# A change to a kernel

A Trainium2 kernel in raw Bass for eight cores. Each change is traced through the code before it is run; then its result is given, and at the end why.

## The inputs

From the reference program:

~~~python
D_MODEL = 1024
BATCH = 1
SEQ = 1024
DEPTH = 1
DEC_BATCH = 8
DEC_SEQ = 1
PAST_LEN = 2048
PAGE_SIZE = 128
SSM_EXPAND = 2
D_INNER = SSM_EXPAND * D_MODEL
SSM_HEAD_DIM = 64
SSM_HEADS = D_INNER // SSM_HEAD_DIM
SSM_GROUPS = 4
SSM_HPG = SSM_HEADS // SSM_GROUPS
D_STATE = 128
CONV_W = 4
CONV_DIM = D_INNER + 2 * SSM_GROUPS * D_STATE
SSD_CHUNK = 128
SB_HEAD_DIM = 64
SB_HEADS = D_MODEL // SB_HEAD_DIM
SB_KV_HEADS = 4
SB_REP = SB_HEADS // SB_KV_HEADS
SB_Q_BLOCK = 128
SB_SCALE = SB_HEAD_DIM ** -0.5
SB_BIAS_INIT = -7.0
D_FF = 4 * D_MODEL
DEEPNORM_ALPHA = (2.0 * DEPTH) ** 0.25
DEEPNORM_BETA = (8.0 * DEPTH) ** -0.25
LN_EPS = 1e-5
RMS_EPS = 1e-5
IN_SIZES = (D_INNER, CONV_DIM, SSM_HEADS, SB_HEADS * SB_HEAD_DIM,
            SB_KV_HEADS * SB_HEAD_DIM, SB_KV_HEADS * SB_HEAD_DIM, 2 * D_MODEL)
IN_DIM = sum(IN_SIZES)
IN_SPLITS = tuple(int(s) for s in np.cumsum(IN_SIZES)[:-1])
kernel_name = "hybrid_ssd_stickbreak_deepnorm_step"
~~~

The reference program's inputs, by name, type and shape, before any split over the cores:

~~~text
x_prompt: float32 [1, 1024, 1024]
x_sample: float32 [8, 1, 1024]
cache_k: float32 [1, 160, 128, 4, 64]
cache_v: float32 [1, 160, 128, 4, 64]
state_ssm: float32 [1, 8, 32, 64, 128]
state_conv: float32 [1, 8, 3, 3072]
page_table: int32 [8, 16]
w_in: float32 [1, 1024, 8736]
conv_w: float32 [1, 4, 3072]
conv_b: float32 [1, 3072]
dt_bias: float32 [1, 32]
a_log: float32 [1, 32]
d_skip: float32 [1, 32]
ssm_norm_w: float32 [1, 2048]
w_ssm_br: float32 [1, 2048, 1024]
w_attn_br: float32 [1, 1024, 1024]
sb_logit_bias: float32 [1, 16]
w_out: float32 [1, 1024, 1024]
ln1_g: float32 [1, 1024]
ln1_b: float32 [1, 1024]
w_up: float32 [1, 1024, 4096]
w_down: float32 [1, 4096, 1024]
ln2_g: float32 [1, 1024]
ln2_b: float32 [1, 1024]
~~~

## The kernel

This version passes the check below. Parts that the changes do not touch are left out, as marked.

~~~python
from contextlib import ExitStack
import numpy as np
import concourse.bass as bass
from concourse import mybir
F32 = mybir.dt.float32
F32R = mybir.dt.float32r
I32 = mybir.dt.int32
ACT = mybir.ActivationFunctionType
ALU = mybir.AluOpType
AX_X = mybir.AxisListType.X
NCORES = 8
D = 1024
SEQ = 1024
NDEC = 8
KT = D // 128
OWN = SEQ // NCORES
OWN0 = SEQ - OWN
NT = SEQ + 2
W = OWN + 1
NCH = SEQ // 128
HALF = NCH // 2
D_INNER = 2048
XT = D_INNER // 128
HEADS = 32
GROUPS = 4
CONV_DIM = D_INNER + 2 * GROUPS * 128
CT = CONV_DIM // 128
# ... lines 28 to 39 left out
NPIECE = NT // 3
PIECES = [(n * NPIECE, (n + 1) * NPIECE) for n in range(3)]
RAWLEN = 3 + SEQ + 4
ACCLEN = RAWLEN - 3
CW = 4 + W
RAWC = 3 + OWN + 4
ACCC = RAWC - 3
NTAIL = 7
U_DT = 0
U_B = U_DT + 1
U_Q = U_B + GROUPS
U_K = U_Q + KT
U_V = U_K + 2
U_C = U_V + 2
U_SLOT = U_C + GROUPS
U_GATE = U_SLOT + 2 * XT
# ... lines 56 to 58 left out
U_UP = U_OUT + KT
U_DOWN = U_UP + UPT
N_UNIT = U_DOWN + 4 * KT
SPLIT = ([U_DT] + [U_B + n for n in range(GROUPS)] + [U_K, U_K + 1, U_V, U_V + 1]
# ... lines 63 to 68 stand in the diff
OBANKS = 5
CENTRE = ((0, 1), (1, 2), (2, 4), (4, 6), (6, 8))
C_ID, C_TRI, C_KEEP, C_FAR, C_ONE, C_LIVE, C_ROW = 0, 128, 256, 384, 512, 640, 650
C_SEL, C_SELJ, C_LATER, C_FOLD, C_END = 651, 779, 795, 923, 939
def build(nc):
    def din(name, shape, dt=F32):
        return nc.dram_tensor(name, shape, dt, kind="ExternalInput").ap()
# ... lines 76 to 81 stand in the diff
    convp_in = din("convp", [128, CT, 8])
    headp_in = din("headp", [HEADS, 2])
    colp_in = din("colp", [128, 3 * 16 + 4 * KT])
    sbd_in = din("sbd", [128, 1])
    pages_in = din("pages", [128, PAGES], I32)
    cache_k = din("cache_k", [N_POOL * 128, 256])
    cache_v = din("cache_v", [N_POOL * 128, 256])
    h0_in = din("h0", [128, XT, 128])
    y_out = dout("y", [128, KT, W])
    kv_out = dout("kv", [128, 4, W])
    hl_out = dout("hl", [XT, 128, 128])
    tail_out = dout("tail", [128, CT, NTAIL])
    hd_out = dout("hd", [128, XT, 128])
    cum_scr = nc.dram_tensor("cum_scr", [HEADS, OWN], F32, kind="Internal").ap()
    with ExitStack() as ctx:
# ... lines 97 to 103 left out
        xh = sb("xh", [128, KT, NT], F32R)
        xl = sb("xl", [128, KT, NT], F32R)
        late = nc.alloc_sbuf_tensor_at("late", [128, 2 * KT * NT], F32, offset=x_at)
        xo = sb("xo", [128, KT, CW])
# ... lines 108 to 130 left out
        raw = sb("raw", [128, RAWLEN + 1])
# ... lines 132 to 140 left out
        tail = sb("tail_sb", [128, CT, NTAIL])
        y1 = sb("y1", [128, 2, W])
        sqacc = sb("sqacc", [128, W])
        t2 = sb("t2", [128, W])
        small = sb("small", [128, 64])
        PS = ctx.enter_context(nc.psum_tensor("PS", [128, 8, 512], F32))
# ... lines 147 to 169 left out
        CE = cut(big, 1024, 2, 2, 128)
# ... lines 171 to 195 left out
        s_w = [sem(f"s_w{n}") for n in range(RING + MORE)]
        s_cst, s_convp, s_par = sem("s_cst"), sem("s_convp"), sem("s_par")
        s_own, s_xo = sem("s_own"), sem("s_xo")
        s_xh, s_xl, s_wh, s_wl = sem("s_xh"), sem("s_xl"), sem("s_wh"), sem("s_wl")
        s_ptab, s_pidx = sem("s_ptab"), sem("s_pidx")
        s_kpg, s_vpg = sem("s_kpg"), sem("s_vpg")
        s_cumw, s_out = sem("s_cumw"), sem("s_out")
        s_h0in, s_hdo = [sem(f"s_h0in{n}") for n in range(4)], [sem(f"s_hdo{n}") for n in range(4)]
        s_kh, s_kl, s_qh, s_ql = sem("s_kh"), sem("s_kl"), sem("s_qh"), sem("s_ql")
        s_cumr = [sem("s_cumr0"), sem("s_cumr1")]
        s_hlo = sem("s_hlo")
        s_unit = sem("s_unit")
        s_raw, s_conv, s_silu, s_tail = sem("s_raw"), sem("s_conv"), sem("s_silu"), sem("s_tail")
        s_rawc, s_convc, s_siluc = sem("s_rawc"), sem("s_convc"), sem("s_siluc")
        s_init = sem("s_init")
# ... lines 211 to 216 left out
        s_wdT, s_wdc, s_od, s_odc = sem("s_wdT"), sem("s_wdc"), sem("s_od"), sem("s_odc")
        s_vtr, s_vtok = sem("s_vtr"), sem("s_vtok")
        s_cb, s_cbm, s_diag, s_bc, s_bcc = sem("s_cb"), sem("s_cbm"), sem("s_diag"), sem("s_bc"), sem("s_bcc")
# ... lines 220 to 225 left out
        s_xtr, s_xw, s_st, s_hl, s_hl1 = sem("s_xtr"), sem("s_xw"), sem("s_st"), sem("s_hl"), sem("s_hl1")
        s_y, s_y1, s_pd, s_ydm, s_yd, s_h = sem("s_y"), sem("s_y1"), sem("s_pd"), sem("s_ydm"), sem("s_yd"), sem("s_h")
# ... lines 228 to 235 left out
        place, loads, before = [], [], []
        for u in range(N_UNIT):
            n = (u - U_GATE) % len(s_w)
            further = u >= U_GATE and n >= RING
            at = n if further else (U_GATE + n if u >= U_GATE else u) % RING
# ... lines 241 to 244 left out
        def tile_at(u):
            return ring[:, place[u]] if place[u] < RING else more[place[u] - RING]
# ... lines 247 to 259 left out
        def _(sp):
            def load(u):
                old = before[u]
                if old in SPLIT and place[u] < RING:
                    sp.wait_ge(s_wl, SPLIT.index(old) + 1)
# ... lines 265 to 274 stand in the diff
            sp.dma_start(convp[:, :, :], convp_in).then_inc(s_convp, 16)
            load(2)
# ... lines 277 to 285 stand in the diff
                    sp.dma_start(kv_out[:, 2:4, :], vT[:, :, OWN0:OWN0 + W]).then_inc(s_out, 16)
            sp.wait_ge(s_tail, CT)
            sp.dma_start(tail_out, tail[:, :, :]).then_inc(s_out, 16)
            for lo in range(0, KT, 2):
                hi = lo + 2
                sp.wait_ge(*normed(1, hi - 2))
                sp.wait_ge(*normed(1, hi - 1))
                sp.dma_start(y_out[:, lo:hi, :], res[:, lo:hi, :]).then_inc(s_out, 16)
            sp.wait_ge(s_out, 16 * 7)
            for n in range(4):
                sp.wait_ge(s_hdo[n], 16 * (XT // 4))
            sp.wait_ge(s_hlo, 16 * XT)
        @block.tensor
        def _(pe):
            mm, tr = nc.tensor.matmul, nc.tensor.transpose
            def passes(out, place, k, hi, lo, start, stop):
                w_hi, w_lo = wh[:, place, k, :], wl[:, place, k, :]
# ... lines 303 to 319 stand in the diff
                        op.then_inc(s_unit, 1)
                    for f in between:
                        f(i)
# ... lines 323 to 325 left out
            def own_tokens(u, out, before=0):
                w = weights(u)
                for k in range(KT):
                    op = mm(out, w[:, k, :], xo[:, k, 4 - before:CW], start=(k == 0), stop=(k == KT - 1))
                op.then_inc(s_unit, 1)
            def turn_tokens(src, b0):
# ... lines 332 to 345 stand in the diff
            pe.wait_ge(s_raw, 1)
            all_tokens(U_B + 2, 3)
            turn_b(1)
            pe.wait_ge(s_raw, 2)
            all_tokens(U_B + 3, 0)
            turn_b(2)
            pe.wait_ge(s_raw, 3)
            pe.wait_ge(s_xo, 16)
# ... lines 354 to 359 left out
            def turn_dt():
# ... lines 361 to 364 left out
                tr(PS[:, 6, 256:288], dtr[:, OWN0:SEQ], ident[0:HEADS, 0:HEADS])
                tr(PS[:, 6, 288:320], dtu[:, 0:OWN], ident[0:HEADS, 0:HEADS])
                for n in range(2):
                    op = mm(PS[:, 6, 320 + 16 * n:336 + 16 * n], sel, dtl[:, 16 * n:16 * n + 16], start=True, stop=True)
# ... lines 369 to 401 left out
            mm(PS[:, 7, 0:1], later, ld[:, 0:1], start=True, stop=True).then_inc(s_later, 1)
# ... lines 403 to 417 left out
            for n in range(GROUPS):
                if n == 3:
                    pe.wait_ge(s_rawc, 1)
                own_tokens(U_C + n, PS[:, n % 3, 0:CW], 4)
                if n == 0:
                    pe.wait_ge(s_odv, 1)
                    for c in range(2):
                        op = mm(PS[:, 7, 256 + 16 * c:272 + 16 * c], odv[:, 128 * c:128 * c + 128], fold, start=True, stop=True)
                    op.then_inc(s_odt, 1)
            pe.wait_ge(s_odc, 4)
            turn_tokens(vT[:, 0, :], 6).then_inc(s_vtr, 1)
            Y, PV, SIN, SOWN = (PS[:, 7, 128 * n:128 * n + 128] for n in range(4))
            def out_y(t):
                pe.wait_ge(s_M, t + 1)
                pe.wait_ge(s_CE, t + 1)
                pe.wait_ge(s_hl, t + 1)
                if t:
                    pe.wait_ge(s_y1, t)
                y = [PS[64 * h:64 * h + 64, 7, 0:128] for h in range(2)]
                for h in range(2):
                    mm(y[h], xdt[:, t % 2, 64 * h:64 * h + 64], M[:, t % 2, h, :], start=True, stop=False)
                for h in range(2):
                    op = mm(y[h], hst[:, t % 2, 64 * h:64 * h + 64], CE[:, t % 2, h, :], start=False, stop=True)
                op.then_inc(s_y, 1)
            def turn_weights(t):
                pe.wait_ge(s_we, t + 1)
                turn_tokens(zb, 5).then_inc(s_wtr, 1)
            def attend(t):
                n, half = t // 2, 1 - t % 2
                pe.wait_ge(s_wtc, t + 1)
                if t:
                    pe.wait_ge(s_y1, t)
                else:
                    pe.wait_ge(s_cbm, 1)
                for kb in range(HALF):
                    for k in range(2):
                        kv = 2 * (n // 4) + k
                        op = mm(PS[64 * k:64 * k + 64, 7, 128:256], vtok[:, HALF * half + kb, 64 * kv:64 * kv + 64],
                                wts[:, 512 * k + 128 * kb:512 * k + 128 * kb + 128], start=(kb == 0), stop=(kb == HALF - 1))
                op.then_inc(s_pv, 1)
            def scores(t):
                n, half = t // 2, 1 - t % 2
                if t:
                    pe.wait_ge(s_ab, t)
                else:
                    pe.wait_ge(s_vtok, 2)
                pe.wait_ge(s_ql, n + 1)
                pe.wait_ge(s_kl, n // 4 + 1)
                keys = slice(512 * half, 512 * half + 512)
                for i, (a, b) in enumerate(((0, 0), (0, 1), (1, 0))):
                    for k in range(2):
                        rows = slice(64 * k, 64 * k + 64)
                        op = mm(PS[:, 3 + k, :], qsplit[rows, a, :], ksplit[rows, b, keys], start=(i == 0), stop=(i == 2))
                op.then_inc(s_sc, 1)
            def turn_x(t):
                pe.wait_ge(s_silu, GROUPS + t + 1)
                pe.wait_ge(s_wtc, t + 1)
                turn_tokens(xs, 5).then_inc(s_xtr, 1)
            def state(t):
                g = t // (XT // GROUPS)
                pe.wait_ge(s_xw, 2 * t + 2)
                pe.wait_ge(s_pvc, t + 1)
                for c in range(NCH):
                    op = mm(SIN if c < NCH - 1 else SOWN, btok[:, c, 128 * g:128 * g + 128], xw[:, 128 * c:128 * c + 128],
                            start=(c in (0, NCH - 1)), stop=(c >= NCH - 2))
                op.then_inc(s_st, 1)
            def slot_zero_b0():
                turn_tokens(vT[:, 1, :], 3).then_inc(s_vtr, 1)
            def slot_zero_b1():
                pe.wait_ge(s_siluc, GROUPS)
                pe.wait_ge(s_vtok, 1)
                for g in range(GROUPS):
                    op = mm(PS[:, 7, 128 * g:128 * g + 128], bown[:, g, 0:OWN], cown[:, g, 0:OWN], start=True, stop=True)
# ... lines 491 to 493 left out
                for n in range(2 * GROUPS):
                    op = mm(PS[:, 5 + n // 4, 128 * (n % 4):128 * (n % 4) + 128], ones, diag[:, n, :], start=True, stop=True)
                op.then_inc(s_bc, 1)
            for t in range(XT):
                u = U_SLOT + 2 * t
                if t == 0:
                    pe.wait_ge(s_kv, 4)
                elif t == 1:
                    pe.wait_ge(s_bcc, 1)
                else:
# ... lines 504 to 523 stand in the diff
                else:
                    pe.wait_ge(s_rawc, GROUPS)
                all_tokens(u + 1, 0, [between])
                if t:
                    state(t - 1)
            def out_units(o, us, src, ready=None):
                if o >= OBANKS:
                    pe.wait_ge(*evacuated(o - OBANKS))
                for n, u in enumerate(us):
                    w = weights(u)
                    for k in range(KT):
# ... lines 535 to 537 left out
                        op = mm(PS[:, o % OBANKS, 0:W], w[:, k, :], src[:, i, :], start=(i == 0),
                                stop=(i == KT * len(us) - 1))
                    op.then_inc(s_unit, 1)
            last = XT - 1
            for n in range(2 * KT):
                if n == 0:
                    pe.wait_ge(s_raw, GROUPS + XT)
                if n == 3:
                    pe.wait_ge(s_ab, XT)
                out_units(O_GATE + n, [U_GATE + n], xo[:, :, 4:CW])
                if n == 1:
                    out_y(last - 1)
                    pe.wait_ge(s_xw, 2 * last)
                    turn_weights(last)
                if n == 3:
                    attend(last)
                    turn_x(last)
                if n == 6:
                    state(last)
                if n == 9:
                    out_y(last)
            pe.wait_ge(s_pvc, XT)
            for n in range(KT):
                out_units(O_ATT + n, [U_ATT + n], aT)
                if n == 3:
                    pe.wait_ge(s_h, 4 * XT)
                    mm(PS[:, 6, 0:W], ones, sqacc[:, :], start=True, stop=True).then_inc(s_rms, 1)
            for n in range(KT):
                out_units(O_SSM + n, [U_SSM + 2 * n, U_SSM + 2 * n + 1], hT)
            def mean(l, o):
                pe.wait_ge(s_acc, 5 * l + 5)
                mm(PS[:, 6, 0:W], ones, racc, start=True, stop=False)
                for n in (KT - 2, KT - 1):
                    pe.wait_ge(*evacuated(o + n))
                    op = mm(PS[:, 6, 0:W], ones, res[:, n, :], start=False, stop=(n == KT - 1))
                op.then_inc(s_mean, 1)
            def variance(l):
                for c, (lo, hi) in enumerate(CENTRE):
                    pe.wait_ge(s_sqs, len(CENTRE) * l + c + 1)
                    for n in range(lo, hi):
                        op = mm(PS[:, 7, 0:W], ones, sqs[:, n, :], start=(n == 0), stop=(n == KT - 1))
# ... lines 579 to 594 left out
        def _(act):
            def fn(out, in_, f, **kw):
                return nc.scalar.activation(out, in_, f, **kw)
            def split_w(u):
                i = SPLIT.index(u)
                act.wait_ge(*loaded(u))
                if i >= SETS:
                    act.wait_ge(s_unit, SPLIT[i - SETS] + 1)
                nc.scalar.copy(wh[:, i % SETS], tile_at(u)).then_inc(s_wh, 1)
            def split_x(k):
                act.wait_ge(s_x[k], 16)
                nc.scalar.copy(xh[:, k, :], xin[k]).then_inc(s_xh, 1)
            def keep_raw(i, ct, b0):
                if i:
                    act.wait_ge(s_conv, 4 * i)
                    act.wait_ge(s_tail, i if i <= GROUPS else i + GROUPS)
                nc.scalar.copy(raw[:, 3:3 + 2 * NPIECE].rearrange("p (a b) -> p a b", a=2), PS[:, b0:b0 + 2, 0:NPIECE])
                nc.scalar.copy(raw[:, 3 + 2 * NPIECE:3 + SEQ], PS[:, b0 + 2, 0:SEQ - 2 * NPIECE])
                nc.scalar.copy(raw[:, 3 + SEQ:6 + SEQ], convp[:, ct, 5:8])
                nc.scalar.copy(raw[:, RAWLEN - 1:RAWLEN], PS[:, b0 + 2, SEQ - 2 * NPIECE:SEQ + 1 - 2 * NPIECE]).then_inc(s_raw, 1)
            def conv_silu(i, own):
                act.wait_ge(s_conv, 4 * i + 4)
                fn(own[:, 0:OWN], xs[:, OWN0:SEQ], ACT.Silu)
                fn(own[:, OWN:OWN + 1], xs[:, ACCLEN - 1:ACCLEN], ACT.Silu).then_inc(s_own, 1)
                act.wait_ge(s_own, i + 1)
                fn(xs[:, :], xs[:, :], ACT.Silu).then_inc(s_silu, 1)
            def keep_all(n, dst, b0):
                act.wait_ge(s_unit, U_K + n + 1)
                nc.scalar.copy(dst.rearrange("p (a b) -> p a b", a=3), PS[:, b0:b0 + 3, 0:NPIECE]).then_inc(s_kv, 1)
            act.wait_ge(s_w[0], 16)
# ... lines 625 to 633 stand in the diff
            split_w(U_B + 1)
            act.wait_ge(s_unit, U_B + 1)
            keep_raw(0, 16, 3)
            split_w(U_B + 2)
# ... lines 638 to 642 left out
            act.wait_ge(s_unit, U_B + 2)
            keep_raw(1, 17, 0)
            split_w(U_B + 3)
# ... lines 646 to 652 left out
            act.wait_ge(s_unit, U_B + 3)
            keep_raw(2, 18, 3)
            act.wait_ge(s_dt, 11)
            fn(dte[:, 0:OWN0], dtv[:, 1:OWN0 + 1], ACT.Exp).then_inc(s_dta, 1)
            fn(dte[:, OWN0:SEQ], dtu[:, 0:OWN], ACT.Exp, bias=dtu[:, OWN - 1:OWN], scale=-1.0).then_inc(s_dta, 1)
            fn(dtl[:, SEQ:SEQ + 1], dtl[:, SEQ:SEQ + 1], ACT.Exp).then_inc(s_dta, 1)
            conv_silu(2, bown[:, 2, :])
            act.wait_ge(s_unit, U_B + 4)
            keep_raw(3, 19, 0)
            def keep_q(n):
                act.wait_ge(s_unit, U_Q + n + 1)
                nc.scalar.copy(qT[:, n, :], PS[:, 3 + n % 3, 0:W]).then_inc(s_qev, 1)
# ... lines 665 to 672 left out
            act.wait_ge(s_cumw, 16)
# ... lines 674 to 690 left out
            for n in range(GROUPS):
                act.wait_ge(s_unit, U_C + n + 1)
                nc.scalar.copy(rawc[:, n, 0:3 + OWN], PS[:, n % 3, 1:4 + OWN])
                nc.scalar.copy(rawc[:, n, 3 + OWN:6 + OWN], convp[:, 20 + n, 5:8])
                nc.scalar.copy(rawc[:, n, RAWC - 1:RAWC], PS[:, n % 3, 4 + OWN:5 + OWN]).then_inc(s_rawc, 1)
# ... lines 696 to 703 left out
            def attention_softplus(t):
                n = t // 2
                act.wait_ge(s_sc, t + 1)
                if t == 0:
                    act.wait_ge(s_tail, 2 * GROUPS)
                    act.wait_ge(s_odc, 4)
# ... lines 710 to 723 left out
            def keep_weights(t):
# ... lines 725 to 727 left out
                nc.scalar.copy(wts, PS[:, 5:7, :].rearrange("p a b -> p (a b)")).then_inc(s_wtc, 1)
            def split_keys(c):
# ... lines 730 to 732 left out
                else:
                    act.wait_ge(s_sc, XT // 2)
                nc.scalar.copy(ksplit[:, 0, :], kT[:, c, 0:SEQ]).then_inc(s_kh, 1)
            def split_queries(n):
# ... lines 737 to 742 left out
                nc.scalar.copy(qsplit[:, 0, :], qT[:, n, 0:OWN]).then_inc(s_qh, 1)
            def store_state(t):
                act.wait_ge(s_pd, 4 * t + 4)
                act.dma_start(hd_out[:, t, :], h0[:, t % 4, :]).then_inc(s_hdo[t % 4], 16)
            def load_state(t):
# ... lines 748 to 762 stand in the diff
                fn(CE[:, t % 2], CE[:, t % 2], ACT.Exp).then_inc(s_ceexp, 1)
            def slot_silu(t):
                if t >= 2:
                    act.wait_ge(s_y1, t - 1)
                    act.wait_ge(s_yd, t - 1)
                conv_silu(GROUPS + t, xown[:, t % 2, :])
            split_keys(0)
            for t in range(XT):
                u = U_SLOT + 2 * t
                if t:
                    act.wait_ge(s_unit, u)
                    keep_raw(GROUPS + t - 1, t - 1, 0)
                act.wait_ge(s_unit, u + 1)
# ... lines 776 to 778 left out
                nc.scalar.copy(hT[:, t, :], PS[:, 5, 0:W]).then_inc(s_zg, 1)
                if t == 0:
                    split_queries(0)
                if t:
                    attention_exp(t - 1)
# ... lines 784 to 790 stand in the diff
                if t:
                    keep_weights(t - 1)
                    act.preload_act_table_set("silu_and_others")
# ... lines 794 to 798 left out
                if t % 2 and t + 1 < XT:
                    split_queries((t + 1) // 2)
                if t == XT // 2 - 1:
                    split_keys(1)
            last = XT - 1
            store_state(last - 1)
            act.wait_ge(s_unit, U_GATE)
            keep_raw(GROUPS + last, last, 0)
            attention_exp(last)
            decay_exp(last)
            def gate(n):
                act.wait_ge(s_unit, U_GATE + n + 1)
# ... lines 811 to 813 left out
            keep_weights(last)
            slot_silu(last)
# ... lines 816 to 820 left out
            def norm_tail(l):
                for c, (lo, hi) in enumerate(CENTRE):
                    act.wait_ge(s_ctr, len(CENTRE) * l + c + 1)
                    fn(sqs[:, lo:hi, :], res[:, lo:hi, :], ACT.Square).then_inc(s_sqs, 1)
# ... lines 825 to 831 left out
            for n in range(UPT):
                act.wait_ge(s_unit, U_UP + n + 1)
# ... lines 834 to 836 left out
        def _(dve):
            v = nc.vector
            tt, ts, stt, copy = v.tensor_tensor, v.tensor_scalar, v.scalar_tensor_tensor, v.tensor_copy
            def split_w(u):
                i = SPLIT.index(u)
                dve.wait_ge(s_wh, i + 1)
                tt(wl[:, i % SETS], tile_at(u), wh[:, i % SETS].bitcast(F32), ALU.subtract).then_inc(s_wl, 1)
            def split_x(k):
                dve.wait_ge(s_xh, k + 1)
                tt(xl[:, k, :], xin[k], xh[:, k, :].bitcast(F32), ALU.subtract).then_inc(s_xl, 1)
            v.memset(wh[:, 0, :, HEADS:128].bitcast(F32), 0.0).then_inc(s_init, 1)
            v.memset(wl[:, 0, :, HEADS:128].bitcast(F32), 0.0).then_inc(s_init, 1)
            v.memset(small[:, 0:1], EPS).then_inc(s_init, 1)
            v.memset(raw[:, 0:3], 0.0).then_inc(s_init, 1)
            v.memset(sqacc[:, :], 0.0).then_inc(s_init, 1)
            v.memset(qbd[:, :, :], 0.0).then_inc(s_init, 1)
            def conv(i, ct):
                dve.wait_ge(s_raw, i + 1)
                if 0 < i <= GROUPS:
# ... lines 856 to 861 stand in the diff
                    stt(xs[:, :], raw[:, k:k + ACCLEN], convp[:, ct, k:k + 1], xs[:, :], ALU.mult, ALU.add).then_inc(s_conv, 1)
            def keep_b(j):
                dve.wait_ge(s_btr, j + 1)
                copy(btok[:, :, 128 * j:128 * j + 128],
                     PS[:, 6:8, :].rearrange("p a (c n) -> p (a c) n", n=128)).then_inc(s_btok, 1)
# ... lines 867 to 875 stand in the diff
            dve.wait_ge(s_unit, U_DT + 1)
            ts(dtr.rearrange("p (a b) -> p a b", a=3), PS[0:HEADS, 0:3, 0:NPIECE], headp[:, 0:1], None, ALU.add).then_inc(s_dt, 1)
            split_w(U_B + 1)
# ... lines 879 to 882 left out
            split_w(U_B + 2)
# ... lines 884 to 890 left out
            split_w(U_B + 3)
# ... lines 892 to 899 left out
            v.memset(dtv[:, OWN0:OWN0 + 1], 0.0).then_inc(s_dt, 1)
            dve.wait_ge(s_dt, 9)
            one_b = cst[0:HEADS, C_ONE:C_ONE + 1]
            dve.wait_ge(s_cst, 16)
# ... lines 904 to 910 left out
            tt(dte[:, 0:SEQ], dte[:, 0:SEQ], dtr[:, 0:SEQ], ALU.mult).then_inc(s_dt, 1)
            ts(dtl[:, 0:16], selj, dtr[:, SEQ:SEQ + 1], None, ALU.mult).then_inc(s_dt, 1)
            ts(dtl[:, 16:32], selj, dtl[:, SEQ:SEQ + 1], None, ALU.mult).then_inc(s_dt, 1)
# ... lines 914 to 919 left out
            tt(tokw[:, :, :], PS[:, 6, 0:320].rearrange("p (c h) -> p c h", h=HEADS),
               live.rearrange("p (c o) -> p c o", o=1).to_broadcast([128, 10, HEADS]), ALU.mult).then_inc(s_tokw, 1)
            copy(dec[:, :, :].rearrange("p a b -> p (a b)"), PS[:, 6, 320:352]).then_inc(s_dec, 1)
            dve.wait_ge(s_qev, KT)
            for c in range(2):
                for k in range(2):
                    copy(qbd[64 * k:64 * k + 64, c, 8 * c + 4 * k:8 * c + 4 * k + 4],
                         qT[64 * k:64 * k + 64, 4 * c:4 * c + 4, OWN]).then_inc(s_qbd, 1)
            for i in range(8):
# ... lines 929 to 931 left out
                copy(kst[:, i % 4, :], PS[:, 6 + i % 2, :]).then_inc(s_kst, 1)
# ... lines 933 to 939 left out
            copy(small[:, 48:49], PS[:, 7, 0:1]).then_inc(s_dd, 1)
# ... lines 941 to 944 left out
            copy(wdT.rearrange("p x j h -> p (x j h)"), PS[:, 6, :]).then_inc(s_wdc, 1)
            dve.wait_ge(s_od, 1)
            copy(odv, PS[:, 7, 0:256]).then_inc(s_odv, 1)
            dve.wait_ge(s_odt, 1)
            for c in range(2):
                for k in range(2):
                    at = 256 + 16 * c + 8 * c + 4 * k
                    copy(aT[64 * k:64 * k + 64, 4 * c:4 * c + 4, OWN], PS[64 * k:64 * k + 64, 7, at:at + 4]).then_inc(s_odc, 1)
# ... lines 953 to 961 left out
            def split_keys(c):
                dve.wait_ge(s_kh, c + 1)
                tt(ksplit[:, 1, :], kT[:, c, 0:SEQ], ksplit[:, 0, :].bitcast(F32), ALU.subtract).then_inc(s_kl, 1)
            def split_queries(n):
                dve.wait_ge(s_qh, n + 1)
                tt(qsplit[:, 1, :], qT[:, n, 0:OWN], qsplit[:, 0, :].bitcast(F32), ALU.subtract).then_inc(s_ql, 1)
            for n, b0 in enumerate((6, 3)):
# ... lines 969 to 972 left out
                copy(vtok[:, :, 128 * n:128 * n + 128],
                     PS[:, b0:b0 + 2, :].rearrange("p a (c d) -> p (a c) d", d=128)).then_inc(s_vtok, 1)
            dve.wait_ge(s_cb, 1)
            tt(cbm, PS[:, 7, :].rearrange("p (g l) -> p g l", g=GROUPS),
               tri.rearrange("p (o l) -> p o l", o=1).to_broadcast([128, GROUPS, 128]), ALU.mult).then_inc(s_cbm, 1)
            dve.wait_ge(s_bc, 1)
            copy(bcd, PS[:, 5:7, :]).then_inc(s_bcc, 1)
            def out_y(t):
                dve.wait_ge(s_y, t + 1)
                if t >= 2:
                    dve.wait_ge(s_h, 4 * (t - 2) + 1)
                stt(y1[:, t % 2, 0:OWN], xown[:, t % 2, 0:OWN], dskip[:, t:t + 1], PS[:, 7, 0:128], ALU.mult,
                    ALU.add).then_inc(s_y1, 1)
            def keep_output(t):
                n = t // 2
                dve.wait_ge(s_pv, t + 1)
                if t % 2:
                    dve.wait_ge(s_pvc, t)
                    tt(aT[:, n, 0:OWN], aT[:, n, 0:OWN], PS[:, 7, 128:256], ALU.add).then_inc(s_pvc, 1)
                else:
                    copy(aT[:, n, 0:OWN], PS[:, 7, 128:256]).then_inc(s_pvc, 1)
            def weigh_x(t):
# ... lines 995 to 997 left out
                if t >= 2:
                    dve.wait_ge(s_y, t - 1)
                tt(xw.rearrange("p (c h d) -> p c h d", h=2, d=64), PS[:, 5:7, :].rearrange("p a (c h d) -> p (a c) h d", h=2, d=64),
                   tokw[:, 0:NCH, 2 * t:2 * t + 2].rearrange("p c (h o) -> p c h o", o=1).to_broadcast([128, NCH, 2, 64]),
                   ALU.mult).then_inc(s_xw, 1)
                tt(xdt[:, t % 2, :].rearrange("p (h d) -> p h d", d=64), PS[:, 6, 384:512].rearrange("p (h d) -> p h d", d=64),
                   tokw[:, 8, 2 * t:2 * t + 2].rearrange("p (h o) -> p h o", o=1).to_broadcast([128, 2, 64]),
                   ALU.mult).then_inc(s_xw, 1)
            def attention_sums(t):
                upper = t % 2 == 0
                heads = lb.rearrange("p (k s) -> p k s", k=2)
                own = heads[:, :, 512 - OWN:512]
                of_own = lambda m: m.rearrange("p (o s) -> p o s", o=1).to_broadcast([128, 2, OWN])
# ... lines 1011 to 1023 left out
                if upper:
                    copy(carry, heads[:, :, 0]).then_inc(s_carry, 1)
# ... lines 1026 to 1028 left out
            def decays(t):
                dve.wait_ge(s_cumr[t % 2], 16 * (t // 2 + 1))
                if t >= 2:
                    dve.wait_ge(s_y, t - 1)
# ... lines 1033 to 1035 left out
            def decays_cb(t):
                dve.wait_ge(s_ceexp, t + 1)
                dve.wait_ge(s_cbm, 1)
                g = t // (XT // GROUPS)
                tt(M[:, t % 2], M[:, t % 2], cbm[:, g:g + 1, :].to_broadcast([128, 2, 128]), ALU.mult).then_inc(s_M, 1)
            def keep_state(t):
                dve.wait_ge(s_st, t + 1)
                if t >= 2:
                    dve.wait_ge(s_y, t - 1)
                if t:
                    dve.wait_ge(s_hlo, 16 * t)
                copy(hst[:, t % 2, :], PS[:, 7, 256:384])
                dve.wait_ge(s_cend, t + 1)
                tt(hlast[:, :].rearrange("p (h d) -> p h d", d=64), PS[:, 7, 256:384].rearrange("p (h d) -> p h d", d=64),
                   cend[:, 2 * t:2 * t + 2].rearrange("p (h o) -> p h o", o=1).to_broadcast([128, 2, 64]),
                   ALU.mult).then_inc(s_hl1, 1)
                dve.wait_ge(s_hl1, t + 1)
                tt(hlast[:, :], hlast[:, :], PS[:, 7, 384:512], ALU.add).then_inc(s_hl, 1)
            def decode_y(t):
# ... lines 1055 to 1060 left out
                stt(y1[:, t % 2, OWN:OWN + 1], xown[:, t % 2, OWN:OWN + 1], dskip[:, t:t + 1], yd, ALU.mult,
                    ALU.add).then_inc(s_yd, 1)
            for t in range(XT):
                u = U_SLOT + 2 * t
# ... lines 1065 to 1078 stand in the diff
                if t:
                    keep_state(t - 1)
                if t % 2 and t + 1 < XT:
                    split_queries((t + 1) // 2)
                if t == XT // 2 - 1:
                    split_keys(1)
            last = XT - 1
            decays(last)
            conv(GROUPS + last, last)
            out_y(last - 1)
            decays_cb(last)
            keep_output(last)
            weigh_x(last)
            decode_y(last)
            keep_state(last)
            out_y(last)
            def bank(o, n_units):
                dve.wait_ge(s_unit, n_units)
                return PS[:, o % OBANKS, 0:W]
            dve.wait_ge(s_gev, 2 * KT)
            dve.wait_ge(s_st, XT)
# ... lines 1100 to 1104 left out
            tt(gT[:, 0:KT, :], gT[:, 0:KT, :], nrm[:, 1:2, :].to_broadcast([128, KT, W]), ALU.mult).then_inc(s_gs, 1)
# ... lines 1106 to 1110 left out
            for n in range(KT):
                stt(res[:, n, :], xo[:, n, 4:CW], ALPHA, bank(O_OUT + n, U_OUT + n + 1), ALU.mult, ALU.add).then_inc(s_bev, 1)
            def norm(l):
# ... lines 1114 to 1116 left out
                for lo, hi in CENTRE:
                    tt(res[:, lo:hi, :], res[:, lo:hi, :], nrm[:, 0:1, :].to_broadcast([128, hi - lo, W]),
# ... lines 1119 to 1137 left out
        def _(pool):
            g_ = nc.gpsimd
            tt, ts, copy = g_.tensor_tensor, g_.tensor_scalar, g_.tensor_copy
            pool.dma_start(ptab[:, :], pages_in).then_inc(s_ptab, 16)
            pool.wait_ge(s_ptab, 16)
            pool.wait_ge(s_cst, 16)
            ts(pidx[:, :], ptab[:, :], 128.0, cst[:, C_ROW:C_ROW + 1], ALU.mult, ALU.add).then_inc(s_pidx, 1)
            pool.wait_ge(s_pidx, 1)
            def load_pages(cache, s):
                for n in range(PAGES):
# ... lines 1148 to 1159 stand in the diff
            load_pages(cache_v, s_vpg)
            for n in range(GROUPS):
                pool.wait_ge(s_rawc, n + 1)
                copy(tail[:, 20 + n, :], rawc[:, n, OWN:OWN + NTAIL]).then_inc(s_tail, 1)
            for n in range(2 * GROUPS):
                if n < GROUPS:
                    pool.wait_ge(s_silu, n + 1)
                    col = bown[:, n, OWN:OWN + 1]
# ... lines 1168 to 1171 left out
            def decay_c(t):
                g = t // (XT // GROUPS)
                pool.wait_ge(s_ceexp, t + 1)
                copy(cend[:, 2 * t:2 * t + 2], CE[:, t % 2, :, OWN - 1]).then_inc(s_cend, 1)
                pool.wait_ge(s_cend, t + 1)
                tt(CE[:, t % 2], CE[:, t % 2], cown[:, g:g + 1, 0:OWN].to_broadcast([128, 2, 128]), ALU.mult).then_inc(s_CE, 1)
            def decode_state(t):
                g = t // (XT // GROUPS)
                xd = small[:, 8 + t:9 + t]
                xcol = xown[:, t % 2, OWN:OWN + 1]
                pool.wait_ge(s_silu, GROUPS + t + 1)
                if t == 0:
                    pool.wait_ge(s_bcc, 1)
                    pool.wait_ge(s_dec, 1)
                pool.wait_ge(s_h0in[t % 4], 16 * (t // 4 + 1))
                tt(xd, xcol, dec[:, 0, t:t + 1], ALU.mult).then_inc(s_pd, 1)
                ts(h0[:, t % 4, :], h0[:, t % 4, :], dec[:, 1, t:t + 1], None, ALU.mult).then_inc(s_pd, 1)
                pool.wait_ge(s_pd, 4 * t + 2)
                if t:
                    pool.wait_ge(s_yd, t)
                ts(t2[:, 0:128], bcd[:, 0, 128 * g:128 * g + 128], xd, None, ALU.mult).then_inc(s_pd, 1)
                pool.wait_ge(s_pd, 4 * t + 3)
                tt(h0[:, t % 4, :], h0[:, t % 4, :], t2[:, 0:128], ALU.add).then_inc(s_pd, 1)
                pool.wait_ge(s_pd, 4 * t + 4)
                tt(t2[:, 0:128], h0[:, t % 4, :], bcd[:, 1, 128 * g:128 * g + 128], ALU.mult).then_inc(s_ydm, 1)
            def gate(t):
                pool.wait_ge(s_y1, t + 1)
                pool.wait_ge(s_yd, t + 1)
                pool.wait_ge(s_zs, t + 1)
                tt(hT[:, t, :], hT[:, t, :], y1[:, t % 2, :], ALU.mult).then_inc(s_h, 1)
                pool.wait_ge(s_h, 4 * t + 1)
                tt(t2[:, :], hT[:, t, :], hT[:, t, :], ALU.mult).then_inc(s_h, 1)
                pool.wait_ge(s_h, 4 * t + 2)
                tt(sqacc[:, :], sqacc[:, :], t2[:, :], ALU.add).then_inc(s_h, 1)
                ts(hT[:, t, :], hT[:, t, :], nrmw[:, t:t + 1], None, ALU.mult).then_inc(s_h, 1)
            for t in range(XT + 1):
                if t:
                    keep_tail(GROUPS + t - 1, t - 1)
                    decay_c(t - 1)
                if t >= 2:
                    gate(t - 2)
                if t:
                    decode_state(t - 1)
                if t:
                    pool.wait_ge(s_hl, t)
                    pool.dma_start(hl_out[t - 1], hlast[:, :]).then_inc(s_hlo, 16)
            gate(XT - 1)
            for n in range(KT):
                pool.wait_ge(s_bev, KT + n + 1)
# ... lines 1221 to 1234 left out
def _tile(w):
    return w.reshape(KT, 128, 128).transpose(1, 0, 2).reshape(128, KT * 128)
def _columns(v):
    return v.reshape(-1, 128).T
# ... lines 1239 to 1280 left out
def kernel(x_prompt, x_sample, cache_k, cache_v, state_ssm, state_conv, page_table,
# ... lines 1282 to 1287 left out
    shared = {
        "wdt": w_in0[:, COL_DT:COL_DT + HEADS].reshape(KT, 128, HEADS).transpose(1, 0, 2),
        "w": _weight_tiles(w_in0, f(w_ssm_br)[0], f(w_attn_br)[0], f(w_out)[0], f(w_up)[0], f(w_down)[0]),
        "headp": np.stack([f(dt_bias)[0], f(a_log)[0]], axis=1),
        "colp": np.concatenate([np.repeat(f(d_skip)[0].reshape(16, 2), 64, axis=1).T,
# ... lines 1293 to 1296 left out
        "cache_k": f(cache_k)[0].reshape(N_POOL * 128, 256),
        "cache_v": f(cache_v)[0].reshape(N_POOL * 128, 256),
# ... lines 1299 to 1302 left out
    for c in range(NCORES):
        n = OWN * (c + 1)
        x = np.zeros((NT, D), np.float32)
        x[SEQ - n:SEQ] = f(x_prompt)[0, :n]
# ... lines 1307 to 1312 stand in the diff
            "h0": f(state_ssm)[0, c].reshape(XT, 128, 128).transpose(1, 0, 2),
        }
        in_maps.append({**shared, **{k: np.ascontiguousarray(a) for k, a in own.items()}})
# ... lines 1316 to 1318 left out
    rows = lambda a: a.transpose(2, 1, 0).reshape(a.shape[2], -1)
# ... lines 1320 to 1322 left out
    tail = [rows(r[c]["tail"]) for c in range(NCORES)]
    prompt = lambda a: np.concatenate([b[:OWN] for b in a])
    sample = lambda a: np.stack([b[OWN:OWN + 1] for b in a])
    kv = (4, HD)
    return (
        prompt(y)[None],
        sample(y),
        prompt(k).reshape(1, 1, SEQ, *kv),
        prompt(v).reshape(1, 1, SEQ, *kv),
        np.ascontiguousarray(r[-1]["hl"].transpose(0, 2, 1)).reshape(1, 1, HEADS, 64, 128),
        tail[-1][None, None, 0:3],
        sample(k).reshape(1, NDEC, 1, *kv),
        sample(v).reshape(1, NDEC, 1, *kv),
        np.stack([r[c]["hd"].transpose(1, 0, 2).reshape(HEADS, 64, 128) for c in range(NCORES)])[None],
        np.stack([t[4:7] for t in tail])[None],
    )
~~~

## The check

Each version is built for the chip and then run in the instruction-level simulator with its race detector on. The run must end, and the outputs must be finite and agree with the reference within bounds. A version can fail by a data race, a semaphore race, a deadlock, NaN or inf, wrong values, a read of memory that it has not written, or a refusal by the build. The simulator fills memory that was never written with NaN and refuses most reads of bytes that still belong to an earlier tile. The race detector takes semaphore waits and drains, with what follows from them, as order. Queue order serves between TensorE's matmuls and transposes, except in the row-tile case below; on another engine it does not order a compute instruction's write after an earlier compute instruction's read, whatever the distance. It also counts as data races, when nothing orders them, two engines on one PSUM bank and 32-partition quadrant, reads included; two matmuls from different row tiles of one tiling mode into one bank and quadrant; and two Pool instructions in which different Q7 cores both read or both write the same 16 partitions, the cores being counted from each operand's start partition. A wait on an engine's compute instruction covers its earlier compute instructions. Most reads of SBUF or PSUM bytes last written under another tensor's name are refused, padding included.

## Change 1, to the kernel above

~~~diff
--- before.py
+++ after.py
@@ -63,6 +63,8 @@
          + [U_SLOT + 2 * t + 1 for t in range(XT)])
 RING = 5
 SETS = 2
+LAG = 2
+WARM = 28
 MORE = (2 * KT * NT - (UPT + 2 * KT) * W) // (KT * 128)
 O_GATE, O_ATT, O_SSM, O_OUT, O_UP = 0, 2 * KT, 3 * KT, 4 * KT, 5 * KT
 O_DOWN = O_UP + UPT
@@ -76,6 +78,7 @@
     def dout(name, shape):
         return nc.dram_tensor(name, shape, F32, kind="ExternalOutput").ap()
     x_in = din("x", [128, KT, NT])
+    xo_in = din("xown_in", [128, KT, CW])
     w_in = din("w", [N_UNIT - 1, 128, KT * 128])
     wdt_in = din("wdt", [128, KT, HEADS])
     cst_in = din("cst", [128, C_END])
@@ -265,10 +268,20 @@
                 elif old is not None:
                     sp.wait_ge(s_unit, old + 1)
                 sp.dma_start(tile_at(u).rearrange("p k n -> p (k n)"), w_in[u - 1]).then_inc(s_w[place[u]], 16)
+            def load_cum(t):
+                if t >= 2:
+                    sp.wait_ge(s_y, t - 1)
+                else:
+                    sp.wait_ge(s_odc, 4)
+                    sp.wait_ge(s_cumw, 16)
+                sp.dma_start(CE[:, t % 2].rearrange("p h l -> p (h l)"),
+                              cum_scr[2 * t:2 * t + 2].rearrange("h l -> (h l)").rearrange("(o n) -> o n", o=1)
+                              .to_broadcast([128, 2 * OWN])).then_inc(s_cumr[t % 2], 16)
             sp.dma_start(wdt, wdt_in).then_inc(s_w[0], 16)
             for k in range(KT):
+                if k == LAG:
+                    load(1)
                 sp.dma_start(xin[k], x_in[:, k, :]).then_inc(s_x[k], 16)
-            load(1)
             sp.dma_start(headp[:, :], headp_in).then_inc(s_par, 16)
             sp.dma_start(colp[:, :], colp_in).then_inc(s_par, 16)
             sp.dma_start(sbd[:, :], sbd_in).then_inc(s_par, 16)
@@ -277,9 +290,12 @@
             sp.dma_start(cst[:, :], cst_in).then_inc(s_cst, 16)
             for u in range(3, RING):
                 load(u)
-            sp.dma_start(xo[:, :, :], x_in[:, :, OWN0 - 4:OWN0 + W]).then_inc(s_xo, 16)
+            sp.dma_start(xo[:, :, :], xo_in).then_inc(s_xo, 16)
             for u in range(RING, N_UNIT):
                 load(u)
+                t, odd = divmod(u - U_SLOT - RING - 1, 2)
+                if not odd and 0 <= t < XT:
+                    load_cum(t)
                 if u == U_SLOT + 2:
                     sp.wait_ge(s_kv, 4)
                     sp.dma_start(kv_out[:, 0:2, :], kT[:, :, OWN0:OWN0 + W]).then_inc(s_out, 16)
@@ -303,17 +319,12 @@
                 mm(out, w_hi, hi, start=start, stop=False)
                 mm(out, w_hi, lo, start=False, stop=False)
                 return mm(out, w_lo, hi, start=False, stop=stop)
-            def all_tokens(u, b0, between=(), k_outer=False):
+            def all_tokens(u, b0, between=()):
                 i_split = SPLIT.index(u)
                 pe.wait_ge(s_wl, i_split + 1)
-                if k_outer:
-                    order = [(k, n) for k in range(KT) for n in range(3)]
-                else:
-                    order = [(k, n) for n in range(3) for k in range(KT)]
+                order = [(k, n) for n in range(3) for k in range(KT)]
                 for i, (k, n) in enumerate(order):
                     lo, hi = PIECES[n]
-                    if k_outer:
-                        pe.wait_ge(s_xl, k + 1)
                     op = passes(PS[:, b0 + n, 0:NPIECE], i_split % SETS, k, xh[:, k, lo:hi], xl[:, k, lo:hi], k == 0,
                                 k == KT - 1)
                     if i == len(order) - 1:
@@ -332,14 +343,31 @@
                 for c in range(NCH):
                     op = tr(PS[:, b0 + c // 4, 128 * (c % 4):128 * (c % 4) + 128], src[:, 128 * c:128 * c + 128], ident)
                 return op
-            all_tokens(U_DT, 0, k_outer=True)
-            pe.wait_ge(s_cst, 16)
+            def step_of_unit(u, b0, k):
+                for n, (lo, hi) in enumerate(PIECES):
+                    op = passes(PS[:, b0 + n, 0:NPIECE], SPLIT.index(u), k, xh[:, k, lo:hi], xl[:, k, lo:hi], k == 0,
+                                k == KT - 1)
+                if k == KT - 1:
+                    op.then_inc(s_unit, 1)
+            pe.wait_ge(s_init, 5)
+            for _ in range(WARM):
+                mm(PS[:, 7, 0:128], sqacc[:, 0:128], sqacc[:, 0:128], start=True, stop=True)
+            pe.wait_ge(s_wl, 1)
+            for k in range(KT + LAG):
+                if k < KT:
+                    pe.wait_ge(s_xl, k + 1)
+                    step_of_unit(U_DT, 0, k)
+                if k == LAG:
+                    pe.wait_ge(s_wl, 2)
+                if k >= LAG:
+                    step_of_unit(U_B, 3, k - LAG)
             def turn_b(j):
+                if j == 0:
+                    pe.wait_ge(s_cst, 16)
                 pe.wait_ge(s_silu, j + 1)
                 if j:
                     pe.wait_ge(s_btok, j)
                 turn_tokens(xs, 6).then_inc(s_btr, 1)
-            all_tokens(U_B, 3)
             pe.wait_ge(s_dt, 1)
             all_tokens(U_B + 1, 0)
             turn_b(0)
@@ -504,20 +532,21 @@
                     pe.wait_ge(s_xw, 2 * t - 2)
                 own_tokens(u, PS[:, 5, 0:W])
                 def between(i):
-                    if i == 5 and t >= 2:
-                        out_y(t - 2)
                     if i == KT - 1 and t == 0:
                         slot_zero_b0()
                     if i == (KT - 1 if t > 1 else KT + 4) and t:
                         pe.wait_ge(s_zg, t + 1)
                         turn_weights(t - 1)
-                    if i == (KT + 3 if t else KT + 5):
+                    if i == KT + 5 and t == 0:
                         scores(t)
                     if i == 2 * KT - 1:
                         if t == 0:
                             slot_zero_b1()
                         else:
+                            scores(t)
                             attend(t - 1)
+                            if t >= 2:
+                                out_y(t - 2)
                             turn_x(t - 1)
                 if t:
                     pe.wait_ge(s_raw, GROUPS + t)
@@ -625,9 +654,9 @@
             act.wait_ge(s_init, 1)
             nc.scalar.copy(wh[:, 0, :, 0:HEADS], wdt).then_inc(s_wh, 1)
             for k in range(KT):
+                if k == LAG:
+                    split_w(U_B)
                 split_x(k)
-                if k == KT - 1:
-                    split_w(U_B)
             act.wait_ge(s_par, 48)
             fn(headp[:, 1:2], headp[:, 1:2], ACT.Exp).then_inc(s_dta, 1)
             act.wait_ge(s_convp, 16)
@@ -748,15 +777,6 @@
                 if t >= 4:
                     act.wait_ge(s_hdo[t % 4], 16 * (t // 4))
                 act.dma_start(h0[:, t % 4, :], h0_in[:, t, :]).then_inc(s_h0in[t % 4], 16)
-            def load_cum(t):
-                if t >= 2:
-                    act.wait_ge(s_y, t - 1)
-                else:
-                    act.wait_ge(s_odc, 4)
-                    act.wait_ge(s_cumw, 16)
-                act.dma_start(CE[:, t % 2].rearrange("p h l -> p (h l)"),
-                              cum_scr[2 * t:2 * t + 2].rearrange("h l -> (h l)").rearrange("(o n) -> o n", o=1)
-                              .to_broadcast([128, 2 * OWN])).then_inc(s_cumr[t % 2], 16)
             def decay_exp(t):
                 act.wait_ge(s_seg, 2 * t + 2)
                 fn(M[:, t % 2], M[:, t % 2], ACT.Exp)
@@ -784,7 +804,6 @@
                     decay_exp(t - 1)
                 if t + 1 < XT:
                     split_w(u + 3)
-                load_cum(t)
                 if t >= 2:
                     store_state(t - 2)
                 load_state(t)
@@ -856,6 +875,8 @@
                     dve.wait_ge(s_btr, i)
                 elif i:
                     dve.wait_ge(s_xtr, i - GROUPS)
+                if i < GROUPS:
+                    copy(tail[:, ct, :], raw[:, SEQ:SEQ + NTAIL]).then_inc(s_tail, 1)
                 ts(xs[:, :], raw[:, 0:ACCLEN], convp[:, ct, 0:1], convp[:, ct, 4:5], ALU.mult, ALU.add).then_inc(s_conv, 1)
                 for k in range(1, 4):
                     dve.wait_ge(s_conv, 4 * i + k)
@@ -867,9 +888,9 @@
             dve.wait_ge(s_wh, 1)
             tt(wl[:, 0, :, 0:HEADS], wdt, wh[:, 0, :, 0:HEADS].bitcast(F32), ALU.subtract).then_inc(s_wl, 1)
             for k in range(KT):
+                if k == LAG:
+                    split_w(U_B)
                 split_x(k)
-                if k == KT - 1:
-                    split_w(U_B)
             dve.wait_ge(s_init, 6)
             dve.wait_ge(s_par, 48)
             dve.wait_ge(s_dta, 1)
@@ -1065,14 +1086,14 @@
                 if t:
                     decays(t - 1)
                     conv(GROUPS + t - 1, t - 1)
-                if t >= 2:
-                    out_y(t - 2)
                 if t:
                     decays_cb(t - 1)
                 if t + 1 < XT:
                     split_w(u + 3)
                 if t:
                     keep_output(t - 1)
+                    if t >= 2:
+                        out_y(t - 2)
                     weigh_x(t - 1)
                     decode_y(t - 1)
                 attention_sums(t)
@@ -1148,12 +1169,11 @@
                     pool.indirect_dma_start(out=page[:, n, :], out_offset=None, in_=cache,
                                             in_offset=bass.IndirectOffsetOnAxis(ap=pidx[:, n:n + 1], axis=0)).then_inc(s, 16)
             pool.wait_ge(s_xl, KT)
+            pool.wait_ge(s_xo, 16)
             load_pages(cache_k, s_kpg)
             def keep_tail(i, ct):
                 pool.wait_ge(s_raw, i + 1)
                 copy(tail[:, ct, :], raw[:, SEQ:SEQ + NTAIL]).then_inc(s_tail, 1)
-            for j in range(GROUPS):
-                keep_tail(j, 16 + j)
             pool.wait_ge(s_dt, 11)
             pool.dma_start(cum_scr, dtu[:, 0:OWN]).then_inc(s_cumw, 16)
             pool.wait_ge(s_ktr, 8)
@@ -1307,6 +1327,7 @@
         x[SEQ] = f(x_sample)[c, 0]
         own = {
             "x": x.T.reshape(KT, 128, NT).transpose(1, 0, 2),
+            "xown_in": x[OWN0 - 4:OWN0 + W].T.reshape(KT, 128, CW).transpose(1, 0, 2),
             "cst": _constants(c),
             "convp": np.concatenate([conv, f(state_conv)[0, c]], axis=0).reshape(8, CT, 128).transpose(2, 1, 0),
             "pages": np.broadcast_to(f(page_table)[c], (128, PAGES)),
~~~

### Trace

1. The diff, hunk by hunk.
 - Constants `LAG = 2`, `WARM = 28`; new DRAM input `xown_in` [128, KT, CW].
 - SP: `load_cum` arrives (CE, `cum_scr`, `s_cumr`, waits on `s_y`, `s_odc`, `s_cumw`); `load(1)` is issued after two x slices; `xo` is loaded from `xo_in`; `load_cum(t)` is placed by unit number.
 - PE: `k_outer` removed; `step_of_unit` interleaves U_DT (banks 0-2) and U_B (banks 3-5); warm-up matmuls read `sqacc` and write bank 7; the `s_cst` wait moves into `turn_b(0)`.
 - PE slots: `scores(t)` moves to i = 15 for t > 0; `out_y(t - 2)` moves from i = 5 to after `attend(t - 1)`.
 - ACT and DVE: `split_w(U_B)` before `split_x(2)`; ACT loses `load_cum`.
 - DVE: tail copies for i < 4 in `conv`, with `s_tail`; `out_y(t - 2)` moves after `keep_output(t - 1)`.
 - Pool: a wait on `s_xo`; the first four `keep_tail` calls go.
 - Host: `xown_in` data.

2. `xo`: the host slice is `x[OWN0 - 4:OWN0 + W]` = rows 892..1024, 133 rows, and CW = 4 + 129 = 133. It is the same range that the old DMA took, and NT = 1026 keeps it in bounds. The tile's name and semaphore are unchanged. Closed.

3. Start of PE. Do the warm matmuls read written bytes? `pe.wait_ge(s_init, 5)`: the fifth memset in DVE order is `v.memset(sqacc[:, :], 0.0)`, 129 columns, and columns 0:128 are read. The output is 128 fp32 columns in bank 7, within one 2 KiB bank, fp32 into PSUM, K = 128. The next printed bank 7 writer is `turn_b(0)`, also on PE; the Trainium skill's PSUM page states that matmuls complete in program order. Closed.

4. Interleaving. ACT raises `s_wh` to 1 (DT), `s_xh` to 2, then `s_wh` to 2 (U_B), then the rest. DVE follows the same order: `s_wl` 1, `s_xl` 2, `s_wl` 2, `s_xl` 3. PE at k = 0 needs `s_xl` 1; at k = 2 it needs `s_xl` 3 and `s_wl` 2, then runs U_B k = 0 from set 1. At k = 7, DT sets `stop` and raises `s_unit` to 1; U_B k = 5 follows; at k = 9, U_B k = 7 raises `s_unit` to 2. Each of six banks holds one group, so no `first_mm` clears another's bits. `load(1)` has no earlier occupant, so SP does not block. Closed.

5. `s_cst`: the first transposes using `ident` are in `turn_b(0)`, which now waits 16 before them. Closed.

6. Tail copies. DVE reads `raw[:, 1024:1031]` after `s_raw` i + 1; the tile has 1032 columns. The next `keep_raw` waits `s_conv` 4i, which follows the copy on DVE and so covers it. Can two engines' increments of `s_tail` confuse a wait? Pool's first comes after `s_rawc` 1, which ACT raises after `keep_raw(3)`, so waits 1..3 meet only DVE's. `attention_softplus(0)` waits for 8 = 4 + 4, all of them; `keep_raw(4)` follows it on ACT and asks 4; `keep_raw(5)` asks 9, which only `keep_tail(4, 0)` can supply. The total is 4 + 4 + 16 = 24 = CT. Closed.

7. Pool's `s_xo` wait: SP reaches the `xo` DMA after loads 3 and 4, which have no old occupant. No cycle there.

8. `load_cum` on SP. u = U_SLOT + 6 + 2t: t = 0 at U_SLOT + 6, t = 2 at U_SLOT + 10, t = 15 at U_SLOT + 36. The DMA for t = 0 waits `s_odc` 4 and `s_cumw` 16. For t = 2 it waits `s_y` ≥ 1, which PE's `out_y(0)` supplies and which covers the reads of `CE[:, 0]`. PE slot 2 needs units U_SLOT + 4 and + 5, both loaded earlier. Thus the move makes no cycle, provided that PE reaches `out_y(0)`.

9. Does PE reach it? New code at i = 2*KT - 1: `scores(t)`, `attend(t - 1)`, `if t >= 2: out_y(t - 2)`, `turn_x(t - 1)`. Unchanged `attend(t)` has `pe.wait_ge(s_wtc, t + 1)` and `if t: pe.wait_ge(s_y1, t)`.
 - Slot 0: no attend.
 - Slot 1: `attend(0)` takes the `s_cbm` branch and runs; `keep_output(0)` follows on DVE.
 - Slot 2: `scores(2)` waits `s_ab` 2; `attend(1)` then waits `s_y1` ≥ 1.

10. Who raises `s_y1`? DVE's `out_y`: `dve.wait_ge(s_y, t + 1)` and then the `stt` with `.then_inc(s_y1, 1)`. The first is `out_y(0)`, needing `s_y` ≥ 1. The printed source of `s_y` is PE's `out_y(0)`, whose only slot-loop call is at t = 2, now behind `attend(1)` in the same `between(15)`. In the old order it was issued at i = 5, before the attend. So PE waits for `s_y1` 1, DVE's `out_y(0)` waits for `s_y` 1, and PE cannot issue the increment.

11. Could an omitted line supply `s_y1` = 1 early? PE's own `out_y(1)` waits `s_y1` 1 and the tail's `attend(15)` waits 15 after `out_y(14)`, so the count is one per `out_y`. An extra increment would unbalance those waits; nothing printed gives one.

12. DVE closes a second loop: its slot 2 now runs `keep_output(1)` first, which waits `s_pv` 2, raised by `attend(1)`. DVE therefore stands before `out_y(0)` as well. Even with DVE's old order the PE cycle of step 10 would remain. SP also stops at `load_cum(2)` on `s_y` 1, as a consequence.

13. A middle slot, t = 8, would want `s_y1` ≥ 7 before `out_y(6)`, which supplies the seventh. The last slot, t = 15, wants 14 before `out_y(13)`. The pattern is the same throughout; slot 2 is met first.

14. Weighing: the startup, tail, `xo` and CE changes all close. The cycle in slot 2 does not depend on timing, and no certain earlier fault was found. The forecast is a hang in slot 2, with PE at `attend(1)` on `s_y1` ≥ 1 and DVE at `keep_output(1)` on `s_pv` ≥ 2.

Verdict before the run: it deadlocks (chance of passing: 3 in 100).

### Result

The version deadlocked.

~~~text
DeadlockException: Deadlock detected!
simulate(): machine quiescent with 37 timeline(s) still parked — deadlock:
  Core 0: DVE waits for PE, PE waits for DVE.
  Core 0: DVE is stuck at I-6218 (EventSemaphore, just before kernel.py:1012): s_pv (Sem211) is 1 and must be >= 2. PE I-1753 (Matmult, kernel.py:483) would add 1, but comes 7 instructions after I-1746, where PE is stuck; 14 more instructions would add to it.
  Core 0: PE is stuck at I-1746 (Matmult, kernel.py:483): s_y1 (Sem219) is 0 and must be >= 1. DVE I-6221 (TensorScalarPtr, kernel.py:1005) would add 1, but comes 2 instructions after I-6218, wh
~~~

## Trying a fix

Step 10 found it: PE at `attend(1)` wants `s_y1` 1, and DVE at `keep_output(1)` wants `s_pv` 2. The repair needs `s_hl` t for attend, `s_pvc` t before the moved `out_y`, and `s_y1` kept in the tail, so that bank 7 stays exclusive.

~~~diff
--- before.py
+++ after.py
@@ -475,5 +475,5 @@
                 pe.wait_ge(s_wtc, t + 1)
                 if t:
-                    pe.wait_ge(s_y1, t)
+                    pe.wait_ge(s_hl, t)
                 else:
                     pe.wait_ge(s_cbm, 1)
@@ -547,4 +547,5 @@
                             attend(t - 1)
                             if t >= 2:
+                                pe.wait_ge(s_pvc, t)
                                 out_y(t - 2)
                             turn_x(t - 1)
@@ -580,4 +581,5 @@
                     turn_weights(last)
                 if n == 3:
+                    pe.wait_ge(s_y1, last)
                     attend(last)
                     turn_x(last)
~~~

In slot 2 `attend(1)` waits for `keep_state(0)`, which DVE finishes in slot 1, so the cycle opens. The count `s_hl` t also covers `out_y(t - 2)` on DVE; `s_pvc` t keeps `out_y` off bank 7 during `keep_output`. State follows `s_xw` 2t, which covers the later `out_y` read. The tail keeps its old wait. The main risk is a race in the moved CE loads or in left-out lines that the deadlock hid. Chance of passing: 82 in 100.

The patched version passed the check.

The run confirms that the cycle is gone and that the check finds no fault in the patched version, which was not run on a chip. The wait of DVE at `keep_output(1)` was found in step 12, not in step 10. The patch cures the fault, and the moves of `scores(t)` on PE and of `out_y(t - 2)` on PE and DVE stay. `out_y(t - 2)` and what PE has queued behind it now wait for DVE's `keep_output(t - 1)`. Bank 7 requires some order of the two: with only the wait in `attend` relaxed, no printed wait would keep PE's writes of `out_y(t - 2)` out of that bank while `keep_output(t - 1)` reads it. The deadlock hid this second fault of the change. The tail's `s_y1` wait is the old one, and no hunk was tested alone.

## Why change 1 failed

The rule comes from the code: a queued wait cannot be met by an increment queued behind it, nor by one on another engine that depends on such an increment. Before the change, `out_y(t - 2)` came first on both engines, and the `s_y1` wait in `attend` also ordered DVE's reads of bank 7 before PE's writes. A chip would hang too (not run); the Trainium skill's debugging page lists unsatisfiable semaphore waits as a cause of hangs.

The trace in hindsight. Steps 9 and 10 hold and decide the case, and step 12 adds the loop that the message prints.

The result settles step 11's doubt: `s_y1` is still 0, so no omitted line supplies it early. Step 6 rests partly on left-out lines: "`keep_raw(4)` follows it on ACT" needs the unprinted call of `attention_softplus(0)`. Step 12's claim that SP stops on `s_y` is likely; the printed part of the message does not name SP. The trace did not note that the moved `out_y(t - 2)` had no wait for `keep_output(t - 1)` on bank 7.

The patched version changes only waits in `attend`, in `between` and before the tail's `attend(last)`. It leaves the lines of steps 2 to 8 as they are, so its pass supports those closings under the check.

To carry over. When a producer is moved behind a consumer on one engine's queue, check whether the consumer still waits for a count that depends on that producer, through the other engine as well, and which bank reads that wait protected before it is relaxed.
